# A change to a kernel

A Trainium2 kernel in Tile. Each change is traced through the code before it is run; then its result is given, and at the end why.

## The inputs

From the reference program:

~~~python
D_MODEL = 1024
BATCH = 1
SEQ = 512
DEPTH = 1
HEAD_DIM = 64
RWKV_WIDTH = D_MODEL // 2
RWKV_HEADS = RWKV_WIDTH // HEAD_DIM
DECAY_LORA = 64
ICLR_LORA = 64
RWKV_GN_EPS = 64e-5
NSA_WIDTH = D_MODEL // 4
NSA_HEADS = NSA_WIDTH // HEAD_DIM
N_BRANCH = 3
CMP_BLOCK = 32
CMP_STRIDE = 16
SEL_BLOCK = 64
SEL_TOPK = 16
WINDOW = 512
MEM_LEN = 256
MEM_WIDTH = D_MODEL // 4
MEM_HEADS = 4
MEM_HEAD_DIM = MEM_WIDTH // MEM_HEADS
MIX_WIDTH = RWKV_WIDTH + NSA_WIDTH + MEM_WIDTH
ROPE_THETA = 500000.0
ROPE_DIM = HEAD_DIM // 4
Q_BLOCK = 128
NORM_EPS = 1e-6
NEG_INF = -1e30
FORCE_SCORE = 1e4
RWKV_SIZES = (RWKV_WIDTH, RWKV_WIDTH, RWKV_WIDTH, RWKV_WIDTH, DECAY_LORA, ICLR_LORA)
NSA_SIZES = (NSA_WIDTH, NSA_WIDTH, NSA_HEADS * N_BRANCH) + (HEAD_DIM,) * 6
MEM_SIZES = (MEM_WIDTH, MEM_WIDTH)
RWKV_COLS = sum(RWKV_SIZES)
NSA_COLS = sum(NSA_SIZES)
MEM_COLS = sum(MEM_SIZES)
IN_COLS = RWKV_COLS + NSA_COLS + MEM_COLS
DEPTH_2 = 2
CHUNK = 64
QBLOCK = 128
EPS = 1e-6
SB_DH = 64
def setup_inputs(seed=0):
    out = dict(first_inputs(seed))
    for name, value in second_inputs(seed + 1).items():
        if name != "x":
            out[name + "_2"] = value
    return out
def setup_inputs(seed=0):
    import zlib
    import numpy as np
    out = dict(_drawn_inputs(seed))
    spreads = {}
    factors = {'rwkv_w_up': 8.0,
     'rwkv_k_k': 3.803,
     'rwkv_ln_w': 3.191,
     'rwkv_ln_b': 6.769,
     'nsa_gate_b': 4.463,
     'nsa_out_g': 2.962,
     'mem_out_g': 2.835,
     'ev_norm_2': 3.02,
     'diff_lq1_2': 8.0,
     'diff_subln_2': 5.265,
     'mla_g_cq_2': 8.0,
     'mla_g_ckv_2': 8.0,
     'od_norm_2': 6.231,
     'xa_norm_2': 8.0,
     'xa_mem_norm_2': 8.0,
     'final_norm_2': 2.845}
    for name, (base, spread) in spreads.items():
        noise = np.random.default_rng([zlib.crc32(name.encode()), seed]).standard_normal(out[name].shape)
        drawn = base * np.exp(spread * noise) if base else spread * noise
        out[name] = jnp.asarray(drawn.astype(out[name].dtype))
    for name, factor in factors.items():
        out[name] = (out[name] * factor).astype(out[name].dtype)
    return out
~~~

## The kernel

This version passes the check below. Parts that the changes do not touch are left out, as marked.

~~~python
import itertools
import math
from collections import namedtuple
from contextlib import ExitStack, contextmanager, nullcontext
import numpy as np
import concourse.bass as bass
import concourse.tile as tile
from concourse import mybir
F32 = mybir.dt.float32
F32R = mybir.dt.float32r
BF16 = mybir.dt.bfloat16
AF = mybir.ActivationFunctionType
ALU = mybir.AluOpType
AX = mybir.AxisListType
P = 128
T = 512
D = 1024
NT = 4
KD = 8
CH = 64
NCH = T // CH
MASKED = -float(2.0 ** 100)
EPS = 1e-6
AHEAD = 2
# ... lines 25 to 30 stand in the diff
        "nsa_cmp_k_w2", "nsa_cmp_v_w1", "nsa_cmp_v_w2", "nsa_gate_b", "nsa_out_g", "mem_norm_g",
        "w_mem_kv", "mem_out_g", "w_out", "norm_final_g", "mem_2", "ev_norm_2", "ev_w_in_2",
        "diff_lq1_2", "diff_lk1_2", "diff_lq2_2", "diff_lk2_2", "diff_subln_2", "mla_g_cq_2",
        "mla_w_uq_2", "mla_g_ckv_2", "mla_w_ukv_2", "ev_w_out_2", "od_norm_2", "sb_w_in_2",
        "sb_w_out_2", "xa_norm_2", "xa_mem_norm_2", "xa_wq_2", "xa_wkv_2", "xa_wo_2", "mlp_norm_2",
        "mlp_w1_2", "mlp_w2_2", "final_norm_2"]
_VECS = [("rwkv_mu", 17), ("rwkv_w0", 4), ("rwkv_a0", 4), ("rwkv_k_k", 4), ("rwkv_k_a", 4),
         ("rwkv_r_k", 4), ("rwkv_ln_w", 4), ("rwkv_ln_b", 4), ("nsa_out_g", 2), ("mem_out_g", 2),
         ("norm_in_g", 8), ("mem_norm_g", 8), ("norm_final_g", 8), ("ev_norm_2", 8), ("od_norm_2", 8),
         ("diff_subln_2", 1), ("mla_g_cq_2", 2), ("mla_g_ckv_2", 1),
         ("xa_norm_2", 16), ("xa_mem_norm_2", 16), ("mlp_norm_2", 16), ("final_norm_2", 8)]
def _tables():
    p = np.arange(P)[:, None]
    c = np.arange(P)[None, :]
    out = {}
    out["ident"] = (p == c).astype(np.float32)
    half = np.arange(CH)
    s = (p % CH)
    out["prmask"] = np.concatenate([(s < half[None]), (s <= half[None])], 1).astype(np.float32)
    out["blk2"] = np.concatenate([(p // CH == j) for j in range(2)], 1).astype(np.float32)
    out["qmask"] = np.concatenate([(p % CH // 32 == j) for j in range(2)], 1).astype(np.float32)
    out["seg"] = np.broadcast_to((np.arange(T) % CH != 0), (P, T)).astype(np.float32)
    out["causal"] = np.where(c <= p, 0.0, MASKED).astype(np.float32)
    out["strict"] = np.where(c < p, 0.0, MASKED).astype(np.float32)
    out["chunk"] = np.where((c // CH) <= (p // CH), 0.0, MASKED).astype(np.float32)
    u = np.arange(T)[None, :] - 3 * P
    out["dist"] = np.where((np.arange(T)[None, :] - 3 * P) // CH <= p // CH, -np.abs(p - u) * 8.0,
                           MASKED).astype(np.float32)
    blk = 16 * np.arange(32)[None, None, :] + 31
    tt = (np.arange(NT)[None, :, None] * P + np.arange(P)[:, None, None])
    ok = (blk <= tt) & (np.arange(32)[None, None, :] < 31)
    out["cmpmask"] = ok.reshape(P, NT * 32).astype(np.float32)
    def rope(theta, h):
        inv = (np.float32(theta) ** (-np.arange(h, dtype=np.float32) / np.float32(h))).astype(np.float32)
        ang = (np.arange(T, dtype=np.float32)[:, None] * inv[None, :]).astype(np.float32).astype(np.float64)
        a = np.concatenate([np.cos(ang), np.sin(ang)], 1).astype(np.float32)
        return a.reshape(NT, P, 2 * h).transpose(1, 0, 2).reshape(P, NT * 2 * h)
    out["ropen"] = rope(500000.0, 8)
    out["ropem"] = rope(10000.0, 32)
    return out
def tile_kernel(ctx, tc, a, cst, cols, out, dbg=None):
    nc = tc.nc
    PSUM = bass.MemoryType.PSUM
    V, S, G, PE = nc.vector, nc.scalar, nc.gpsimd, nc.tensor
    NF, NX = (dbg or {}).get("npg", (17, 24))
    def tap(name, ap):
        if dbg is not None and name in dbg:
# ... lines 78 to 80 left out
    wpool = ctx.enter_context(tc.tile_pool(name="wpool", bufs=2))
    pages = ctx.enter_context(tc.tile_pool(name="pages", bufs=1))
    ps_acc = ctx.enter_context(tc.tile_pool(name="ps_acc", bufs=1, space=PSUM))
    far = ctx.enter_context(tc.tile_pool(name="far", bufs=1, space=bass.MemoryType.DRAM))
    banks = ctx.enter_context(tc.tile_pool(name="banks", bufs=2, space=PSUM))
    def ps_a():
        return ps_acc.tile([P, 512], F32, name="acc", tag="acca")
# ... lines 88 to 90 left out
    def acc_ps():
        side[0] += 1
        return (ps_a, ps_b)[side[0] % 2]()
    def ps_r():
        return banks.tile([P, 512], F32, name="psr", tag="psr")
    def ps_c():
# ... lines 97 to 100 left out
    def of(*kinds):
        turn[0] += 1
        return kinds[turn[0] % len(kinds)]()
    def ps_x():
        return of(ps_r, ps_c, ps_f)
    def ps_any():
        return of(ps_r, ps_c, ps_f, acc_ps)
# ... lines 108 to 111 left out
        t_ = pages.tile([P, 2, T], dt, name=name, tag="py", bufs=10)
# ... lines 113 to 119 left out
    pf, ph, pe, pe1, pet, pot, pss, psq, prb, pcs, pvs, pft, pft1, pyb, pwk, pwt, pyn, pcl, pnk, pmp, pmo, pxh = map(
        page, ("pf", "h", "e", "e1", "et", "o", "ss", "sq", "rb", "c", "vs", "ft", "ft1", "yb", "wk", "wt", "yn", "cl", "nk", "mp", "mo", "xh"))
    def pgr(name, new):
        return (new(name + "h", F32R), new(name + "l", F32R))
# ... lines 124 to 126 left out
    def space(name, side, *kinds, wides=0, mem=0):
        with tc.tile_pool(name=name, bufs=1, side=side, reuse_waits="tile") as pool:
            for *ks, n in kinds:
                for k in ks:
                    role[k] = paged(pool, ks[0], n)
            if wides:
                role["wide"] = lambda name: pool.tile([P, 1024], F32, name=name, tag="wide", bufs=wides)
            if mem:
                role["mem"] = lambda name: pool.tile([P, 256], F32, name=name, bufs=1)
            yield
    def second_pages():
        role.clear()
        ctx.enter_context(space("second", "left", ("pf", NX), ("h", 16), ("e", "e1", 6), ("et", 4), ("o", 4),
# ... lines 140 to 170 left out
    def run(g):
        for _ in g:
            pass
    def last_matmul():
        return next(i for i in reversed(nc.cur_bb.bb.instructions) if i.engine == mybir.EngineType.PE)
    def weave(g, n, *others):
        z = [0] * len(others)
        for i, _ in enumerate(g):
            for q, (o, m, queued) in enumerate(others):
                while z[q] < m and z[q] * n <= i * m:
                    with tc.issue_after(last_matmul()) if queued else nullcontext():
                        next(o, None)
                    z[q] += 1
        for o, _, _ in others:
            run(o)
    def stow(src, name):
        dst = far.tile([P, T], F32, name="far_" + name)
        nc.sync.dma_start(out=dst, in_=src)
        return dst
    def fetch(src, new, name):
        dst = new(name)
        nc.sync.dma_start(out=dst, in_=src)
        return dst
# ... lines 194 to 202 left out
        raw = wpool.tile(shape, F32, name="wraw", tag="wraw", bufs=2)
        for sel, src in loads:
            nc.sync.dma_start(out=sel(raw), in_=src)
        hi = wpool.tile(shape, F32R, name="whi", tag="whi", bufs=2)
# ... lines 207 to 209 left out
    def wunit(W, k0, nk, c0, w):
        rows = lambda k, n, c, w_: W[k * P:(k + n) * P, c:c + w_].rearrange("(k p) c -> p k c", p=P)
        if isinstance(c0, tuple):
            wh = w // len(c0)
            return wsplit([P, nk, w], [(lambda r, i=i: r[:, :, i * wh:(i + 1) * wh], rows(k0, nk, c, wh))
                                       for i, c in enumerate(c0)])
        return wsplit([P, nk, w], [(lambda r: r, rows(k0, nk, c0, w))])
    def proj_T(W, c0, w, X, evac, N=T, k0=0, bank=acc_ps, pre=()):
        nk = len(X)
# ... lines 219 to 223 left out
        for c, cw in parts:
            nm = cw // P
            accs = [bank() for _ in range(nm)]
            for u in range(0, nk, 4):
                hi, lo = pre[u // 4] if pre else wunit(W, k0 + u, 4, c, cw)
                for m in range(nm):
                    for k in range(4):
# ... lines 231 to 233 left out
                        for i, (l_, r_) in enumerate(((hi, xh), (hi, xl), (lo, xh))):
                            PE.matmul(accs[m][:, :N], l_[:, k, mc], r_[:, :N], start=(kk == 0 and i == 0),
                                      stop=(kk == nk - 1 and i == 2))
                    if u + 4 == nk:
# ... lines 238 to 240 left out
    def proj_N(W, c0, w, X, evac, ntok=NT, k0=0, bank=acc_ps):
        nk = len(X)
        for c in range(0, w, 256):
            cw = min(256, w - c)
            units = [wunit(W, k0 + u, 4, c0 + c, cw) for u in range(0, nk, 4)]
            for t in range(ntok):
                acc = bank()
                ts_ = slice(t * P, (t + 1) * P)
                for kk in range(nk):
                    hi, lo = units[kk // 4]
                    xh, xl = X[kk]
                    for i, (l_, r_) in enumerate(((xh, hi), (xh, lo), (xl, hi))):
                        PE.matmul(acc[:, :cw], l_[:, ts_], r_[:, kk % 4, :], start=(kk == 0 and i == 0),
                                  stop=(kk == nk - 1 and i == 2))
                evac(t, c, cw, acc[:, :cw])
                yield
    def proj_wide(W, c0, w, X, evac):
        nk = len(X)
        accs = [bank() for bank in (acc_ps, ps_f) for _ in range(2)]
        for u in range(0, nk, 2):
            hi, lo = wunit(W, u, 2, c0, w)
            for t in range(NT):
                ts_ = slice(t * P, (t + 1) * P)
                for k in range(2):
                    xh, xl = X[u + k]
                    for i, (l_, r_) in enumerate(((xh, hi), (xh, lo), (xl, hi))):
                        PE.matmul(accs[t][:, :w], l_[:, ts_], r_[:, k], start=(u + k == 0 and i == 0),
                                  stop=(u + k == nk - 1 and i == 2))
                if u + 2 == nk:
# ... lines 270 to 272 left out
        V.tensor_scalar(dst, src, scale, eps, op0=ALU.mult, op1=ALU.add)
        return G.tensor_tensor(out=dst, in0=dst, in1=mhalf[:, :dst.shape[1]], op=ALU.pow)
    xT = []
    class Norm:
# ... lines 277 to 294 left out
        def part(self, j):
            self.h.append(pgr("h", ph))
            split(xT[j], self.h[j][0], self.h[j][1], self.gain[:, j:j + 1])
        def totals(self, ss):
            pt = ps_r()
# ... lines 300 to 307 left out
        def broadcast(self, rn):
            pb = ps_r()
# ... lines 310 to 350 left out
    def out_proj(W, X, nm):
# ... lines 352 to 354 left out
        yield from proj_T(W, 0, D, X, evac, bank=ps_any)
    def softmax_map(ps, E, sm, scale=1.0):
        nm = small.tile([P, 1], F32, name="nm", tag="nm")
        V.tensor_reduce(nm, ps, axis=AX.X, op=ALU.max, negate=True)
# ... lines 359 to 401 left out
        V.scalar_tensor_tensor(out=d4[:, :, 1], in0=s3, scalar=scale, in1=d4[:, :, 0].bitcast(F32), op0=ALU.mult,
                               op1=ALU.subtract)
    def whole_v(dst, po, hs, os_):
        S.copy(dst[hs], po[os_])
        V.tensor_tensor(out=dst[hs], in0=po[hs], in1=dst[hs], op=ALU.add)
# ... lines 407 to 410 left out
    held = []
# ... lines 412 to 422 left out
    def mem_norm(name, gname, g0, res, bank=acc_ps, new=pf):
# ... lines 424 to 426 left out
        for q in range(KD // 2):
# ... lines 428 to 430 left out
            hp = pgr("mh", new)
# ... lines 432 to 457 left out
        yield
    def late_constants():
        V.tensor_copy(identb, ident)
        for n in ("causal", "strict", "chunk"):
            off, w = cols[n]
            m = pe("mask")[:, :P]
            nc.sync.dma_start(out=m, in_=cst[:, off:off + w])
            V.tensor_copy(maskb[n], m)
        e = []
        for i in (1, 2):
            lql = pe("lam")
            lq, lk = lql[:, :64], lql[:, 64:128]
            for t_, n in ((lq, f"diff_lq{i}_2"), (lk, f"diff_lk{i}_2")):
                src = a[n]
                nc.sync.dma_start(out=t_, in_=bass.AP(tensor=src.tensor, offset=src.offset, ap=[[0, P], [1, 64]]))
            d_ = small.tile([P, 1], F32, name=f"ld{i}", bufs=1)
            V.scalar_tensor_tensor(out=lq, in0=lq, scalar=1.0, in1=lk, op0=ALU.mult, op1=ALU.mult, accum_out=d_)
            e_ = small.tile([P, 1], F32, name=f"le{i}", bufs=1)
            S.activation(e_, d_, AF.Exp)
            e.append(e_)
        V.tensor_tensor(out=lam, in0=e[0], in1=e[1], op=ALU.subtract)
        V.tensor_scalar(lam, lam, lam_init, None, op0=ALU.add)
    def first_block():
        Y = [None] * KD
        mp, np_, late = {}, {}, []
        with space("first", "left", ("pf", "e", "o", NF - 1), ("vs", 4)), space("yb", "right", ("yb", 4)):
            with space("proj", "right", ("h", 16), ("rb", 1)):
                with space("pu", "left", ("u", 2), wides=1):
                    with space("feat", "left", ("ft", "ss", "sq", 6), ("ft1", 6), ("c", 3)):
                        W, nrm, pre = a["w_in"][0], [], []
                        nm = Norm("norm_in_g", 0, (G, V))
                        def start(j):
                            nm.part(j)
                            if j % 4 == 0:
                                pre.append(wunit(W, j, 4, 2048, 128))
                        load_x(start)
                        h = nm.h
                        def norms():
                            for j in range(KD):
                                nm.square(nm.ss, j, xT[j])
                            nrm.extend(nm.finish())
                        lora = pcs("lora")
                        run(shifted(h, nrm, W, 2048, 128, [lora], [16], norms, pre, ps_f))
                        xT.clear()
# ... lines 502 to 518 stand in the diff
            load_x()
        second_pages()
        nm = Twice("norm_final_g", "ev_norm_2")
        run(out_proj(a["w_out"][0], Y, nm))
        return nm
    def by_row(dst, rb):
        def evac(m, ps):
            V.tensor_tensor(out=dst[m], in0=ps, in1=rb[:, :ps.shape[1]], op=ALU.mult)
        return evac
    def by_token(dst, rn, eng="a"):
        def evac(t, c, w, ps):
            if eng == "a":
                S.activation(dst(t, c, w), ps, AF.Copy, scale=rn[:, t:t + 1])
            else:
                V.tensor_scalar(dst(t, c, w), ps, rn[:, t:t + 1], None, op0=ALU.mult)
        return evac
    def shifted(h, nrm, W, c0, w, dst, mus, before=None, pre=(), bank=acc_ps):
        def evac(m, ps):
            if before:
                before()
            raw = px("raw")
            V.tensor_tensor(out=raw, in0=ps, in1=nrm[1], op=ALU.mult)
            df = px("df")
            G.tensor_tensor(out=df[:, 1:], in0=raw[:, :T - 1], in1=raw[:, 1:], op=ALU.subtract)
            S.mul(df[:, 0:1], raw[:, 0:1], -1.0)
            V.scalar_tensor_tensor(out=dst[m], in0=df, scalar=vcol("rwkv_mu", mus[m]), in1=raw, op0=ALU.mult,
                                   op1=ALU.add)
        yield from proj_T(W, c0, w, h, evac, bank=bank, pre=pre)
    Rwkv = namedtuple("Rwkv", "pairs inverse gates chunks")
    def rwkv(h, nrm, W, lora, Y):
        NB = 4
        b4 = lambda t_: t_.rearrange("p (b c) -> p b c", b=NB)
        c3 = lambda t_: t_.rearrange("p (c t) -> p c t", t=CH)
        seg, prm = load_const("seg", pcs), load_const("prmask")
        blk2, qm = load_const("blk2"), load_const("qmask")
        hv = small.tile([P, 4, 4], F32, name="hv", bufs=1)
        hw0, ha0, hka, oka = (hv[:, i] for i in range(4))
        v4 = lambda n: vec[:, VO[n]:VO[n] + 4]
        V.tensor_scalar(hw0, v4("rwkv_w0"), 0.5, None, op0=ALU.mult)
        V.tensor_scalar(ha0, v4("rwkv_a0"), 0.5, None, op0=ALU.mult)
        V.tensor_scalar(hka, v4("rwkv_k_a"), 0.5, None, op0=ALU.mult)
        V.tensor_scalar(oka, v4("rwkv_k_a"), -0.5, 1.0, op0=ALU.mult, op1=ALU.add)
        up = pcs("lora_up")
        nc.sync.dma_start(out=up[0:64, :], in_=a["rwkv_w_up"][0])
        nc.sync.dma_start(out=up[64:128, :], in_=a["rwkv_a_up"][0])
# ... lines 564 to 577 left out
        KB, AR, vs, bo, pc, gt = [], [], [], [], [], []
        def pairs():
            rkv = []
            def project(j):
                rT, kT, vT = px("rT"), px("kT"), pvs("vT")
                yield from shifted(h, nrm, W, (512 + j * P, j * P), 256, [kT, rT], [4 + j, j])
                yield from shifted(h, nrm, W, 1024 + j * P, P, [vT], [8 + j])
                rkv.append((rT, kT, vT))
            def features(j):
                rT, kT, vT = rkv[j]
                bank, new = ((ps_r, pft), (ps_c, pft1))[j % 2]
# ... lines 589 to 625 left out
                kb, ar = (pages.tile([P, NCH, 2, CH], F32, name=n, tag="py", bufs=10) for n in ("kb", "ar"))
# ... lines 627 to 654 left out
            run(project(0))
            for j in range(4):
                if j < 3:
                    run(project(j + 1))
                yield from features(j)
        def gates():
            gt.extend(px("gT") for _ in range(4))
            yield from shifted(h, nrm, W, 1536, 512, gt, [12, 13, 14, 15])
            for j in range(4):
                gate_silu2(gt[j], px)
                gt[j] = stow(gt[j], "gt")
# ... lines 666 to 669 left out
        def inverse():
            Ld = wide("Ld").rearrange("p (i j) -> p i j", j=32)
            V.transpose(out=Ld, in_=Ud)
            Xf = wide("Xd")
            Xd = Xf.rearrange("p (c i) -> p c i", i=32)
            G.memset(Xf, 0.0)
            G.memset(Xf[:, ::33], 1.0)
            yield
            tmp = wide("Xt").rearrange("p (c i) -> p c i", i=32)
            for i in range(31):
                for eng, c0, c1 in ((V, 0, min(i + 1, CUT)), (G, CUT, i + 1)):
                    if c0 < c1:
                        n = (slice(None), slice(c0, c1), slice(i + 1, 32))
                        sh = [P, c1 - c0, 31 - i]
                        eng.tensor_tensor(out=tmp[n], in0=Xd[:, c0:c1, i, None].to_broadcast(sh),
                                          in1=Ld[:, None, i + 1:, i].to_broadcast(sh), op=ALU.mult)
                        eng.tensor_tensor(out=Xd[n], in0=Xd[n], in1=tmp[n], op=ALU.add)
                yield
            Ys = wide("Ys").rearrange("p (i b) -> p i b", b=32)
            V.transpose(out=Ys, in_=Xd.rearrange("p c i -> p i c"))
            Xs = wide("Xs").rearrange("p (c b) -> p c b", b=32)
            V.transpose(out=Xs, in_=Xd)
            for j in range(4):
                bs = slice(8 * j, 8 * j + 8)
                yb = pyb("Yb").rearrange("p (b x i) -> p b x i", x=2, i=32)
                V.tensor_tensor(out=yb, in0=Ys[:, :, bs].rearrange("p i b -> p b i")[:, :, None].to_broadcast(
                    [P, 8, 2, 32]), in1=qm[:, None, :, None].to_broadcast([P, 8, 2, 32]), op=ALU.mult)
                u3 = U12[j // 2][:, 256 * (j % 2):256 * (j % 2) + 256].rearrange("p (b t) -> p b t", t=32)
                pl = (ps_r, ps_c)[j % 2]().rearrange("p (x b t) -> p x b t", x=2, t=32)
                Lx = page("lx")("Lx")[:, :256].rearrange("p (b t) -> p b t", t=32)
                for hh in range(2):
                    q0, q1 = slice(64 * hh, 64 * hh + 32), slice(64 * hh + 32, 64 * hh + 64)
                    for b in range(8):
                        PE.matmul(pl[q1, 0, b], u3[q0, b], Xs[q0, :, 8 * j + b], start=True, stop=True)
                    S.copy(Lx[q1], pl[q1, 0])
                for hh in range(2):
                    q0, q1 = slice(64 * hh, 64 * hh + 32), slice(64 * hh + 32, 64 * hh + 64)
                    for b in range(8):
                        PE.matmul(pl[q0, 1, b], Lx[q1, b], Ys[q1, :, 8 * j + b], start=True, stop=True)
                    S.activation(yb[q0, :, 1], pl[q0, 1], AF.Copy, scale=-1.0)
                Yb.append(yb.rearrange("p b x i -> p b (x i)"))
        order = [(j + i, g) for j in (0, 2) for g in range(2) for i in range(2)]
        def prep(it):
            j, g = order[it]
            bank = ps_r
# ... lines 715 to 765 left out
        def scan(it):
            j, g = order[it]
            MM, Kn, VS, WT, Gn = wk.pop(it)
            bank = ps_c()
# ... lines 770 to 796 left out
            S.copy(ys[j][:, 256 * g:256 * g + 256], bank[:, 256:])
        def close(j):
            y3 = c3(ys[j])
            mean = small.tile([P, NCH], F32, name="gmean", tag="gmean")
            V.tensor_reduce(mean, y3, axis=AX.X, op=ALU.add)
            V.tensor_scalar(mean, mean, 1.0 / CH, None, op0=ALU.mult)
            yc = pcl("yc")
            V.tensor_tensor(out=c3(yc), in0=y3, in1=mean[:, :, None].to_broadcast([P, NCH, CH]), op=ALU.subtract)
            rs = heads_rs(c3(yc), NCH, CH, 64e-5, pcl)
            V.tensor_tensor(out=c3(yc), in0=c3(yc), in1=rs[:, :, None].to_broadcast([P, NCH, CH]), op=ALU.mult)
            yT = pcl("yT")
            for g_ in range(2):
                pt = b4(ps_r())
                for bi in range(NB):
                    PE.transpose(pt[0:64, bi], c3(yc)[:, 4 * g_ + bi], ident)
                for hs in H:
                    V.tensor_scalar(c3(yT)[hs, 4 * g_:4 * g_ + 4], pt[0:64, :, hs], vcol("rwkv_ln_w", j)[hs],
                                    vcol("rwkv_ln_b", j)[hs], op0=ALU.mult, op1=ALU.add)
            bv = pcl("bv")
            V.tensor_tensor(out=bv, in0=vs[j], in1=head_bcast(bo[j], bv, ps_r), op=ALU.mult)
            G.tensor_tensor(out=yT, in0=yT, in1=bv, op=ALU.add)
            V.scalar_tensor_tensor(out=yT, in0=yT, scalar=0.5, in1=fetch(gt[j], pcl, "gtb"), op0=ALU.mult, op1=ALU.mult)
            tap(f"y_{j}", yT)
            Y[j] = ypair("y")
            split(yT, Y[j][0], Y[j][1])
        def chunks():
            for it in range(AHEAD):
                yield from prep(it)
            for it in range(8):
                yield from scan(it)
                if it + AHEAD < 8:
                    yield from prep(it + AHEAD)
                if order[it][1]:
                    close(order[it][0])
                    yield
        return Rwkv(pairs, inverse, gates, chunks)
    def gate_silu2(x_, new):
        th = new("th")
        S.activation(th, x_, AF.Tanh, scale=0.5)
        V.scalar_tensor_tensor(out=x_, in0=th, scalar=1.0, in1=x_, op0=ALU.add, op1=ALU.mult)
    def gated_out(o, sg, late, y0, gname, oT):
        for q in range(2):
            pt = ps_f()
            for z in range(4):
                PE.transpose(pt[:, z * P:(z + 1) * P], oT[z % 2][:, (2 * q + z // 2) * P:(2 * q + z // 2 + 1) * P], ident)
# ... lines 842 to 848 stand in the diff
    def gated_nat(o, sg, late, y0, gname):
        for q in range(2):
            o3 = o[q].rearrange("p (a c) -> p a c", c=64)
            rs = heads_rs(o3, 8, 64, EPS, pf)
            G.tensor_tensor(out=o3, in0=o3, in1=rs[:, :, None].to_broadcast([P, 8, 64]), op=ALU.mult)
            V.scalar_tensor_tensor(out=o[q], in0=o[q], scalar=0.5, in1=fetch(sg[q], pf, "sgb"), op0=ALU.mult, op1=ALU.mult)
            tap(f"{gname}_{q}", o[q])
        yield
        late.append((o, y0, gname))
    def late_features(late, Y):
        for o, y0, gname in late:
            for i in range(2):
                Y[y0 + i] = ypair("y")
                to_feature([o[t // 2][:, (t % 2) * 256 + i * P:(t % 2) * 256 + (i + 1) * P] for t in range(NT)],
                           Y[y0 + i], vcol(gname, i), ps_f)
                yield
    def half(pages, t):
        return pages[t // 2][:, (t % 2) * 256:(t % 2) * 256 + 256]
    def nsa_proj(h, nrm, W, res):
        q = [pf("nq") for _ in range(2)]
        sg = [pf("nsg") for _ in range(2)]
        kv = [pf("nkv") for _ in range(NT)]
        yield from proj_N(W, 2176, 512, h, by_token(lambda t, c, w: half((q, sg)[c // 256], t), nrm[0]))
        yield from proj_wide(W, 2688, 396, h, by_token(lambda t, c, w: kv[t][:, :w], nrm[0]))
        for i in range(2):
            gate_silu2(sg[i], pe)
            sg[i] = stow(sg[i], "nsg")
        res.update(q=q, sg=sg, kv=kv)
    def nsa(proj, late):
        qn, sg, kv = proj["q"], proj["sg"], proj["kv"]
        gb = small.tile([P, 12], F32, name="ngb", bufs=1)
        src = a["nsa_gate_b"]
        nc.sync.dma_start(out=gb, in_=bass.AP(tensor=src.tensor, offset=src.offset, ap=[[0, P], [1, 12]]))
        gs = small.tile([P, NT, 4, 3], F32, name="ngs", bufs=1)
        gs2 = gs.rearrange("p t h b -> p t (h b)")
        for t in range(NT):
            V.tensor_tensor(out=gs2[:, t], in0=kv[t][:, 0:12], in1=gb, op=ALU.add)
        S.activation(gs2, gs2, AF.Tanh, scale=0.5)
        V.tensor_scalar(gs2, gs2, 0.5, 0.5, op0=ALU.mult, op1=ALU.add)
        yield
        pt = ps_f()
        for t in range(NT):
            PE.transpose(pt[:, t * P:(t + 1) * P], kv[t][:, 12:140], ident)
        odds = pf("odds")
# ... lines 893 to 959 left out
            V.tensor_tensor(out=sc[:, :, hd], in0=sc[:, :, hd], in1=ci, op=ALU.add)
        sc2 = scp.rearrange("p (a c) -> p a c", c=32)
        mx = small.tile([P, 16], F32, name="cmx", bufs=1)
        V.tensor_reduce(mx, sc2, axis=AX.X, op=ALU.max)
        V.tensor_tensor(out=sc2, in0=sc2, in1=mx[:, :, None].to_broadcast([P, 16, 32]), op=ALU.subtract)
        S.activation(scp, scp, AF.Exp)
        for hd in range(4):
            V.tensor_tensor(out=sc[:, :, hd], in0=sc[:, :, hd], in1=cm, op=ALU.mult)
        sm = small.tile([P, 16], F32, name="csm", bufs=1)
        V.tensor_reduce(sm, sc2, axis=AX.X, op=ALU.add)
        V.tensor_scalar(sm, sm, 1e-30, None, op0=ALU.max)
        V.reciprocal(sm, sm)
        V.tensor_tensor(out=sm, in0=sm, in1=gs.rearrange("p t h b -> p (t h) b")[:, :, 0], op=ALU.mult)
        o = [pmo("no") for _ in range(2)]
        def oat(t):
            return o[t // 2][:, (t % 2) * 256:(t % 2) * 256 + 256].rearrange("p (h d) -> p h d", d=64)
        for t in range(NT):
            pt = ps_f()
            PE.transpose(pt[:, :P], scp[:, t * P:(t + 1) * P], ident)
            ct = pet("cT")
            S.copy(ct[:, :P], pt[:, :P])
            po = ps_f()
            PE.matmul(po[:, :256], ct[:, :P], vc[:, :256], start=True, stop=True)
            V.tensor_tensor(out=oat(t), in0=po[:, :256].rearrange("p (h d) -> p h d", d=64),
                            in1=sm[:, 4 * t:4 * t + 4, None].to_broadcast([P, 4, 64]), op=ALU.mult)
        yield
        rp = load_const("ropen").rearrange("p (t c) -> p t c", t=NT)
        tmp = small.tile([P, 4, 4, 8], F32, name="rtmp", bufs=1)
        for t in range(NT):
            for src_, nh in ((half(qn, t), 4), (kv[t][:, 140:204], 1), (kv[t][:, 268:332], 1)):
                s4 = src_.rearrange("p (h d) -> p h d", d=64)
                co = rp[:, t, None, 0:8].to_broadcast([P, nh, 8])
                si = rp[:, t, None, 8:16].to_broadcast([P, nh, 8])
                tm = [tmp[:, i, 0:nh] for i in range(4)]
                x1, x2 = s4[:, :, 0:8], s4[:, :, 8:16]
                for tt_, (x_, y_) in zip(tm, ((x1, co), (x2, si), (x2, co), (x1, si))):
                    G.tensor_tensor(out=tt_, in0=x_, in1=y_, op=ALU.mult)
                G.tensor_tensor(out=x1, in0=tm[0], in1=tm[1], op=ALU.subtract)
                G.tensor_tensor(out=x2, in0=tm[2], in1=tm[3], op=ALU.add)
        yield
        qr = [pnk("nqr", F32R) for i in range(4)]
        q_transposed((qr[:2], qr[2:]), lambda d_, p_: stack_q(p_, d_, 0.125))
        kr = {}
        for n, c0 in (("s", 140), ("w", 268)):
            pt = ps_f()
            for t in range(NT):
                PE.transpose(pt[0:64, t * P:(t + 1) * P], kv[t][:, c0:c0 + 64], ident)
            kr[n] = pgr("nk" + n, pmp)
            for hh in range(2):
                S.copy(kr[n][0][H[hh]], pt[0:64])
                V.tensor_tensor(out=kr[n][1][H[hh]], in0=pt[0:64], in1=kr[n][0][H[0]].bitcast(F32), op=ALU.subtract)
        yield
        for br, (n, c0) in enumerate((("s", 204), ("w", 332))):
            for t in range(NT):
                n_ = (t + 1) * P
                for hd in range(4):
                    ps = of(ps_f, ps_f, ps_a)
                    stacked_qk(ps, qr[hd], *kr[n], t, max(n_, 256))
                    PE.matmul(ps[:, t * P:n_], identb, maskb["causal"], start=False, stop=True)
                    E = pe("E")
                    sm = column("sm")
                    softmax_map(ps[:, :n_], E[:, :n_], sm)
                    rc = column("rc")
                    V.reciprocal(rc, sm)
                    V.tensor_tensor(out=rc, in0=rc, in1=gs[:, t, hd, 1 + br:2 + br], op=ALU.mult)
                    po = times_v(ps, E, t + 1, lambda k: kv[k][:, c0:c0 + 64], 64,
                                 None)
                    V.scalar_tensor_tensor(out=oat(t)[:, hd], in0=po, scalar=rc, in1=oat(t)[:, hd], op0=ALU.mult,
                                           op1=ALU.add)
                    yield
        yield from gated_nat(o, sg, late, 4, "nsa_out_g")
    def memory_kv(res):
        M = {}
        yield from mem_norm("mem", "mem_norm_g", 0, M)
        hm, mrn, mrb = M["h"], M["rn"], M["rb"]
        kh = [pf("mkh", F32R) for _ in range(2)]
        kl = [pf("mkl", F32R) for _ in range(2)]
        vn = [pf("mvn", F32R) for _ in range(2)]
        half_ = lambda t_, i: t_[:, 256 * i:256 * i + 256]
        def k_evac(m, ps):
            kf = pf("mkf")[:, :256]
            V.tensor_tensor(out=kf, in0=ps, in1=mrb[:, :256], op=ALU.mult)
            stack_k(kf, [half_(kh[m], i) for i in range(2)], [half_(kl[m], i) for i in range(2)])
        yield from proj_T(a["w_mem_kv"][0], 0, 256, hm, k_evac, N=256)
        yield from proj_N(a["w_mem_kv"][0], 256, 256, hm, lambda t, c, w, ps: stack_v(ps, vn[t], 4, mrn[:, t:t + 1]),
                          ntok=2)
        res.update(kh=[half_(kh[i // 2], i % 2) for i in range(4)], kl=[half_(kl[i // 2], i % 2) for i in range(4)], vn=vn)
    def memory_q(h, nrm, W, res):
        q = [pmp("mq", F32R) for _ in range(4)]
        gt = [pf("mgt") for _ in range(2)]
        qsc = small.tile([P, NT], F32, name="mqsc", bufs=1)
# ... lines 1051 to 1061 stand in the diff
            Es = [pe("mE") for _ in range(2)]
            for t in range(NT):
                ps = ps_f()
                stacked_qk(ps, q[hd], kh[hd], kl[hd], t, 256, stop=True)
                E = half(Es, t)
                sm, rc = column("sm"), column("rc")
                softmax_map(ps[:, :256], E, sm, qsc[:, t:t + 1])
# ... lines 1069 to 1075 stand in the diff
                    PE.transpose(pt[:, t * P:(t + 1) * P], half(Es, t)[:, k * P:(k + 1) * P], ident)
                eh, el = pgr("mET", pet)
                split(pt, eh, el)
                vk = vn[k][:, hd * P:(hd + 1) * P]
                if k:
                    PE.matmul(po[0:64], vk[:, 0:64], el, start=False, stop=False)
                PE.matmul(po, vk, eh, start=k == 0, stop=k == 1)
                if not k:
                    PE.matmul(po[0:64], vk[:, 0:64], el, start=False, stop=False)
                yield
            whole_v(oT[hd // 2], po, hs, H[1 - hd % 2])
        yield from gated_out(o, gt, late, 6, "mem_out_g", oT)
    def rope_natural(src, nh, t, rp):
        co = rp[:, t, None, 0:32].to_broadcast([P, nh, 32])
        si = rp[:, t, None, 32:64].to_broadcast([P, nh, 32])
        tmp = pf("rm").rearrange("p (i h d) -> p i h d", i=4, d=32)
        tm = [tmp[:, i, 0:nh] for i in range(4)]
        x1, x2 = src[:, :, 0:32], src[:, :, 32:64]
        for tt_, (x_, y_), eng in zip(tm, ((x1, co), (x2, si), (x2, co), (x1, si)), (V, V, G, G)):
            eng.tensor_tensor(out=tt_, in0=x_, in1=y_, op=ALU.mult)
        V.tensor_tensor(out=x1, in0=tm[0], in1=tm[1], op=ALU.subtract)
        G.tensor_tensor(out=x2, in0=tm[2], in1=tm[3], op=ALU.add)
    def even_mixer(nm, nxt, kv0):
        W = a["ev_w_in_2"][0]
        rn, rb = nm.finish()
        h = nm.h
        Y = [None] * KD
        load_const("dist")
        load_const("ropem")
        rp = K["ropem"].rearrange("p (t c) -> p t c", t=NT)
        distr = pcs("distr", F32R)
        S.copy(distr, K["dist"])
        identr = pcs("identr", F32R)
        for hd in range(4):
            S.activation(identr[:, hd * P:(hd + 1) * P], ident, AF.Copy, scale=2.0 ** (-2.0 * (hd + 1)))
        Q, KH, KL = [], [], []
        avn = [x_ for _ in range(2) for x_ in pair("avn")]
        cn = [pf("cn") for _ in range(NT)]
        run(proj_wide(W, 1536, 448, h, by_token(lambda t, c, w: cn[t][:, :w], rn)))
        release()
        def diff_proj(i):
            def new(n):
                return [x_ for _ in range(n // 2) for x_ in ypair("aqk")] if i else [pf("aqk", F32R) for _ in range(n)]
            KH.extend(new(4))
            KL.extend(new(4))
# ... lines 1121 to 1129 left out
            yield from proj_T(W, tuple(c + 256 * i + P * m for c in (0, 512) for m in range(2)), 512, h, evac)
            yield from proj_N(W, 1024 + 256 * i, 256, h, by_token(
# ... lines 1132 to 1167 left out
        L = {}
        def mla_proj():
# ... lines 1170 to 1175 left out
            cqT = [pgr("cq", pf) for i in range(2)]
# ... lines 1177 to 1179 left out
            ckT = pgr("ck", pf)
            to_feature([cn[t][:, 256:384] for t in range(NT)], ckT, vcol("mla_g_ckv_2"), acc_ps)
            kr = L["kr"] = pgr("kr", pf)
# ... lines 1183 to 1185 left out
            for hh in range(2):
                S.copy(kr[0][H[hh]], pt[0:64])
                V.tensor_tensor(out=kr[1][H[hh]], in0=pt[0:64], in1=kr[0][H[0]].bitcast(F32), op=ALU.subtract)
# ... lines 1189 to 1235 left out
        def mla_attention():
            qnT, knT, qr, kr, vn = (L[n] for n in ("qnT", "knT", "qr", "kr", "vn"))
            sc_ = 192.0 ** -0.5
            for hd in range(4):
                o = pot("lo")
                for t in range(NT):
                    n_ = (t + 1) * P
                    ps = ps_x()
                    stacked_qk(ps, qr[hd], kr[0], kr[1], t, max(n_, 256))
                    PE.matmul(ps[:, :n_], qnT[hd][:, t * P:(t + 1) * P], knT[hd][:, :n_], start=False, stop=False)
                    PE.matmul(ps[:, t * P:n_], identb, maskb["chunk"], start=False, stop=True)
                    E = pe("lE")
# ... lines 1248 to 1260 left out
        run(diff_proj(0))
        run(diff_attention((0, 1)))
        run(diff_proj(1))
        run(mla_proj())
        run(diff_attention((2, 3)))
# ... lines 1266 to 1268 left out
        run(mla_attention())
        run(kv)
        release()
        nx = nxt()
        run(out_proj(a["ev_w_out_2"][0], Y, nx))
        return nx
    def odd_mixer(nm, nxt, kv1):
        W = a["sb_w_in_2"][0]
# ... lines 1277 to 1282 left out
        V.tensor_scalar(qsc2, rn, 0.125, None, op0=ALU.mult)
        zero = pcs("zero")
        V.memset(zero, 0.0)
        def sb_proj(gq, R):
            n1, n2 = (pss, psq) if gq % 2 else (pf, pf)
            R["v"] = vn = [(pot if gq % 2 else pf)("svn", F32R) for _ in range(NT)]
            R["k"] = kh = [pf("skh", F32R) for _ in range(4)]
            R["l"] = kl = [n("skl", F32R) for n in (n2, n2, pf, pf)]
            R["q"] = qs = [n1("sqs", F32R) for _ in range(4)]
# ... lines 1292 to 1300 left out
            yield from proj_T(W, 256 * gq, 256, h, q_evac, bank=bank)
            yield from proj_T(W, 1024 + 256 * gq, 256, h, k_evac, bank=bank)
            yield from proj_N(W, 2048 + 256 * gq, 256, h, v_evac, bank=bank)
        def sb_attention(gq, R):
            qs, kh, kl, vn = (R[n] for n in "qklv")
            for pr in range(2):
                yf = prb("yf")
                for i in range(2):
                    hs = H[i]
                    po = ps_f()
                    for t0 in (0, 2):
                        B = []
                        for t in (t0, t0 + 1):
                            n_ = (t + 1) * P
                            ps = of(ps_r, ps_c)
# ... lines 1316 to 1327 left out
                        yield from times_vt(po, t0, B, lambda k: vn[k][:, 256 * pr + P * i:256 * pr + P * i + P])
                    whole_v(yf, po, hs, H[1 - i])
# ... lines 1330 to 1332 left out
        def times_vt(po, t0, B, v):
            for k0 in range(0, t0 + 2, 2):
                pt = of(ps_r, ps_c)
# ... lines 1336 to 1341 left out
                for k in (k0, k0 + 1):
# ... lines 1343 to 1346 left out
                    if k:
                        PE.matmul(po[0:64, ts_], vk[:, 0:64], el[:, es], start=False, stop=False)
                    PE.matmul(po[:, ts_], vk, eh[:, es], start=k == 0, stop=k == t0 + 1)
                    if not k:
                        PE.matmul(po[0:64, ts_], vk[:, 0:64], el[:, es], start=False, stop=False)
                yield
        R = [{} for _ in range(4)]
        run(sb_proj(0, R[0]))
        kv = iter(()) if 1 in EARLY_KV else cross_kv(1, kv1)
        for gq in range(4):
# ... lines 1357 to 1359 left out
            run(sb_attention(gq, R[gq]))
            run(sb_proj(gq + 1, R[gq + 1]) if gq < 3 else kv)
        release()
        nx = nxt()
        run(out_proj(a["sb_w_out_2"][0], Y, nx))
        return nx
    mem2 = {}
    def cross_kv(i, res, early=False):
# ... lines 1368 to 1370 left out
        W = a["xa_wkv_2"][i]
        for n in "kv":
            res[n] = []
        def evac(n, half_, ps):
# ... lines 1375 to 1381 left out
            if early and half_:
                res[n][-1] = stow(res[n][-1], "x" + n)
        units = [(n, g, u) for n in "kv" for g in range(4) for u in range(2)]
        load = lambda n, g, u: wunit(W, 4 * u, 4, (n == "v") * D + 256 * g, 256)
# ... lines 1386 to 1414 left out
    def cross(i, kv, nm, nxt):
# ... lines 1416 to 1420 left out
        V.tensor_scalar(qsc, rn, 0.0625, None, op0=ALU.mult)
        def xa_proj(hd, R):
            R["q"] = q = [pgr("xq", pf) for _ in range(2)]
            yield from proj_T(a["xa_wq_2"][i], 256 * hd, 256, h, lambda m, ps: split(ps, *q[m]),
                              bank=acc_ps if hd else ps_any)
        def xa_attention(hd, R):
            q, (k_, v_) = R["q"], (pgr("xs", pot) for _ in range(2))
            for src, dst in ((kT[hd], k_), (vn[hd], v_)):
                split(fetch(src, pf, "xkv") if i in EARLY_KV else src, *dst)
            three = ((0, 0), (0, 1), (1, 0))
            Es = []
            for t in range(NT):
                ps = of(ps_r, ps_c)
# ... lines 1434 to 1444 left out
            for z in range(2):
                pt = of(ps_r, ps_c)
                for t in range(NT):
                    PE.transpose(pt[:, t * P:(t + 1) * P], Es[t][:, z * P:(z + 1) * P], ident)
                ET.append(pgr("xET", pet))
                split(pt, *ET[z])
            yield
            for m in range(2):
                po = ps_f()
                for z in range(2):
                    for n, (vi, ei) in enumerate(three):
                        PE.matmul(po, v_[vi][:, 256 * z + m * P:256 * z + (m + 1) * P], ET[z][ei],
                                  start=z == n == 0, stop=z == 1 and n == 2)
                Y[2 * hd + m] = ypair("y")
                split(po, *Y[2 * hd + m])
                yield
        R = [{} for _ in range(4)]
        run(xa_proj(0, R[0]))
        for hd in range(4):
            run(xa_attention(hd, R[hd]))
            if hd < 3:
                run(xa_proj(hd + 1, R[hd + 1]))
        release()
        nx = nxt()
        run(out_proj(a["xa_wo_2"][i], Y, nx))
        return nx
    def mlp(i, nm, nxt):
# ... lines 1472 to 1489 left out
        for g in range(4):
            F = []
            run(up(g, F))
            nx = nxt() if g == 3 else None
            run(down(g, F, nx))
# ... lines 1495 to 1502 left out
    else:
        second_pages()
        load_x()
        late_constants()
# ... lines 1507 to 1551 left out
~~~

## The check

Each version is built for the chip and then run in the instruction-level simulator with its race detector on. The run must end, and the outputs must be finite and agree with the reference within bounds. A version can fail by a data race, a semaphore race, a deadlock, NaN or inf, wrong values, a read of memory that it has not written, or a refusal by the build. The simulator fills memory that was never written with NaN and refuses most reads of bytes that still belong to an earlier tile. Tile gives a tile its slot at its first write; tiles of one tag take their slots in the order in which the code first writes them, while other ready work may be reordered; a deadlock over slots is found when the kernel is built.

## Change 1, to the kernel above

~~~diff
--- before.py
+++ after.py
@@ -25,6 +25,7 @@
 CUT = 12
 EARLY, EARLY0 = 30, 30
 EARLY_KV = (0,)
+FIRST = 14
 FF = 4096
 _INS = ["x", "mem", "norm_in_g", "w_in", "rwkv_mu", "rwkv_w0", "rwkv_w_up", "rwkv_a0", "rwkv_a_up",
         "rwkv_k_k", "rwkv_k_a", "rwkv_r_k", "rwkv_ln_w", "rwkv_ln_b", "nsa_cmp_pos", "nsa_cmp_k_w1",
@@ -502,17 +503,19 @@
                         S.activation(lora[0:64], lora[0:64], AF.Tanh)
                         R = rwkv(h, nrm, W, lora, Y)
                         run(R.pairs())
-                    with space("inv", "left", ("lx", 2), ("et", 4), ("mp", 4), wides=3):
+                    with space("inv", "left", ("lx", 2), wides=3):
                         run(memory_kv(mp))
-                        run(memory_q(h, nrm, W, mp))
-                        weave(R.inverse(), 32, (memory(mp, late), 25, False))
+                        run(R.inverse())
                 blk = space("blk", "left", ("wk", 4), ("wt", 2), ("yn", 2), ("cl", 4), ("mp", 4), ("xh", 8))
                 blk.__enter__()
+                late_constants()
                 run(R.gates())
-                late_constants()
+                chunks = R.chunks()
+                run(itertools.islice(chunks, FIRST))
+                run(memory_q(h, nrm, W, mp))
                 run(nsa_proj(h, nrm, W, np_))
             with space("att", "right", ("nk", 4), ("e", 4), ("et", 4), ("mo", 4)):
-                weave(R.chunks(), 108, (nsa(np_, late), 41, False),
+                weave(chunks, 108 - FIRST, (memory(mp, late), 26, False), (nsa(np_, late), 41, False),
                       (itertools.chain(*(cross_kv(i, kvs[i], True) for i in EARLY_KV)), 133 * len(EARLY_KV), True))
                 run(late_features(late, Y))
             blk.__exit__(None, None, None)
@@ -842,7 +845,7 @@
             p3, o3 = (t_.rearrange("p (a c) -> p a c", c=64) for t_ in (pt, o[q]))
             rs = heads_rs(p3, 8, 64, EPS, pf)
             V.tensor_tensor(out=o3, in0=p3, in1=rs[:, :, None].to_broadcast([P, 8, 64]), op=ALU.mult)
-            V.scalar_tensor_tensor(out=o[q], in0=o[q], scalar=0.5, in1=sg[q], op0=ALU.mult, op1=ALU.mult)
+            V.scalar_tensor_tensor(out=o[q], in0=o[q], scalar=0.5, in1=fetch(sg[q], pf, "sgb"), op0=ALU.mult, op1=ALU.mult)
             tap(f"{gname}_{q}", o[q])
         yield
         late.append((o, y0, gname))
@@ -1051,11 +1054,12 @@
         V.tensor_scalar(qsc, nrm[0], 0.125, None, op0=ALU.mult)
         yield from proj_T(W, 3084, 256, h, lambda m, ps: stack_q(ps, q[2 * m:2 * m + 2]))
         yield from proj_N(W, 3340, 256, h, by_token(lambda t, c, w: half(gt, t), nrm[0]))
+        for i in range(2):
+            gate_silu2(gt[i], pe)
+            gt[i] = stow(gt[i], "mgt")
         res.update(q=q, gt=gt, qsc=qsc)
     def memory(proj, late):
         kh, kl, vn, q, gt, qsc = (proj[n] for n in ("kh", "kl", "vn", "q", "gt", "qsc"))
-        for i in range(2):
-            gate_silu2(gt[i], pe)
         o, oT = pair("mo"), pair("moT")
         for hd in range(4):
             hs = H[hd % 2]
@@ -1069,7 +1073,7 @@
                 V.reciprocal(rc, sm)
                 V.tensor_scalar(E, E, rc, None, op0=ALU.mult)
                 yield
-            po = of(ps_r, ps_c)
+            po = ps_a()
             for k in range(2):
                 pt = ps_f()
                 for t in range(NT):
~~~

### Trace

1. The diff, in order.
   - Constants: `FIRST = 14`.
   - `inv` space: loses `("et", 4)` and `("mp", 4)`. `memory_q` and `memory` leave it, and `R.inverse()` runs alone.
   - `late_constants()` moves ahead of `R.gates()`. It writes `identb`, `maskb`, `lam`.
   - A `chunks` generator runs 14 steps, then `memory_q` runs inside `blk`, then `nsa_proj`.
   - The weave is now `chunks` with n = 94, `memory` with m = 26, `nsa` with m = 41, and cross_kv.
   - `gated_out`: `sg[q]` is fetched from DRAM into a `pf` page.
   - `memory_q`: gates `gt` and stows it. `memory` drops its gating.
   - `memory`: `po` comes from `ps_a()` (tag `acca`) instead of `of(ps_r, ps_c)`.

2. The inverse alone. It uses `wide` (bufs 3), `lx`, `Yb`, `ps_r` and `ps_c`. `Ld`, `Xd`, `Xt`, `Ys`, `Xs` use the same three wide slots as before. `inverse` names neither `pet` nor `pmp`. `memory_kv` allocates from `pf`, and the printed part of `mem_norm` takes `new=pf`. Taking `et` and `mp` out of `inv` therefore strands no printed reader.

3. `late_constants` earlier. It takes `pe("mask")` and `pe("lam")`. Role `e` is at that point the shared pf/e/o role of space `first`, as it was before. `identb` and `maskb` are first read in nsa's attention. The write still precedes every reader, so the move is harmless.

4. The stowed gate. `gate_silu2(gt[i], pe)` writes `gt[i]`, and `stow` DMAs it to a `far` tile of [P, T] F32. `fetch` reads that tile through a new `pf` page in `gated_out`. Both are tracked tiles, so the DRAM write and the later read get a semaphore dependency; the Trainium skill's DMA page says one queue alone would not order them. The `in1` operand is SBUF F32, which VectorE accepts. The name is right as well: `res` carries the `far` tiles and `memory` passes `gt` to `gated_out` as `sg`.

5. Does anything read `h` too late? `memory_q` reads `h` inside `proj`, which closes only after `nsa_proj`. The first 14 chunk steps come after `gates`, so even an early `close` would find `gt[j]`. Nothing is missing here.

6. Where does `mq` live now? `q = [pmp("mq", F32R) for _ in range(4)]`. Role `mp` is set by `blk` with `("mp", 4)`, and the later `att` space lists only nk, e, et, mo. All four `mp` slots are therefore taken by mq[0..3]. They are read by `stacked_qk(ps, q[hd], ...)` in `memory`, so mq[hd] is free only after the t = 3 scores of head hd.

7. Who else takes `mp` in that time? In `nsa`: `kr[n] = pgr("nk" + n, pmp)` for n = "s", "w". `pgr` makes a high and a low page, so four more pages are needed from the same four slots. Earlier, `mq` sat in `inv`'s own `mp`, which was closed before `blk` opened. Now ks.h, ks.l, kw.h and kw.l need mq slots back.

8. The weave by hand. A step z runs at the first i with z·94 ≤ i·m.
   - `memory` yields 4 + 2 = 6 times a head. Scores of head 0 are z = 0..3 (i = 0, 4, 8, 11). Head 1 is z = 6..9 (i = 22, 26, 29, 33). Head 2 is z = 12..15 (i = 44..55). Head 3 is z = 18..21 (i = 66, 69, 73, 76).
   - `nsa` has 2·4·4 = 32 attention yields and one in `gated_nat`. Before attention it has 6, of which four are printed and the rest lie in left-out lines. The `kr` segment is then about z = 5, i = 12. The first "s" attention is about z = 6, i = 14. The first "w" attention is about z = 22, i = 51.
   - The count 26 against 25 yields of `memory` only lets the tail run; `run(o)` would finish it anyway.

9. Is the late release only a delay? At i = 12 the code writes ks.h, which can use mq[0]'s slot after i = 11. Next comes ks.l by `V.tensor_tensor(out=kr[n][1]...)`, which needs a second slot. Only head 1's scores free that one, and they are traced at i = 22..33. Other ready work may be scheduled ahead, so program position alone does not prove a cycle. The needs of head 1 have to be followed.

10. Head 1 needs `Es = [pe("mE") for _ in range(2)]` from tag `e` of `att` (4 slots). The first writes are its softmaxes from i = 22 on. The first nsa `E = pe("E")` is traced at i = 14, before them, in the same tag. Tiles of one tag get their first writes in code order, so nsa's E must be written before head 1's mE. That E comes from `stacked_qk(ps, qr[hd], *kr[n], ...)`, which needs ks.l. The chain is:
    - ks.l waits for mq[1]'s slot.
    - mq[1] waits for all four score products of head 1.
    - Those products need `ps_f` banks. The bank pools have few slots, and each bank is freed by a softmax that writes mE.
    - mE waits behind nsa's E in tag `e`, and E waits for ks.l.

    The nsa score tile also stands ahead of head 1's in its PSUM tag where both use `ps_f`. The ring is closed.

11. Does the result hang on the unseen yields? Suppose ks.l somehow got a slot. kw.l is still the fourth `mp` page and needs the slot of mq[3], read until i = 76, or that of ks.h or ks.l, read until the "s" attention ends. The "w" attention writes its E from about i = 51. Head 3's mE is written from i = 66, behind those E tiles in tag `e`. If kw.l had to wait for mq[3], the same ring would return. `kr` precedes all 32 attention steps, so no placement of the left-out yields puts it past i = 76. Any further `pmp` in the left-out lines would only tighten it.

12. `po = ps_a()`. Tag `acca` is in `ps_acc`, bufs = 1. `po` lives across the yield between k = 0 and k = 1 (head 1: z = 10, 11, i = 37 and 40), and nsa's `of(ps_f, ps_f, ps_a)` may ask for the same bank in between. That nsa score waits for `whole_v`, which waits for k = 1's `pt = ps_f()`. nsa's own later `ps_f` tiles may stand ahead of that `pt`. This is a second possible ring; `times_v` is left out, so it stays open. The matmul order within `po` is unchanged, so its `has_written` behaviour is too.

13. Weighing. Values, operands and DRAM ordering showed no fault. The `mp` pages are over-subscribed: four long-lived mq pages and four kr pages share four slots, while the work that would free mq queues behind the work that needs kr. This is a circular wait over slots, met when the build schedules the kernel. The possible `acca` ring is of the same kind. The forecast is a deadlock found at build.

Verdict before the run: it deadlocks (chance of passing: 7 in 100).

### Result

The version deadlocked.

~~~text
DeadlockException: Deadlock detected!
Tile whi_3102 (needed by I-3104, InstTensorCopy from kernel.py::197) is waiting for a slot of tag 'whi' (without tag= or offset=, a tile's tag is its name) of pool 'wpool' (bufs=2); all of that tag's slots are held by whi_2686, whi_2936.
Tile wraw_3416 (needed by I-3417, InstDMACopy from kernel.py::206) is waiting for a slot of tag 'wraw' (without tag= or offset=, a tile's tag is its name) of pool 'wpool' (bufs=2); all of that tag's slots are held by wraw_3100, wraw_3254.
Tile nksl_3006 (needed by I-3008, InstTensorTensor from kernel.py::1013) is waiting for a slot of tag 'mp' of pool 'blk' (bufs=4); all of that tag's slots are held by mq_1864, mq_1865, mq_1866, nksh_3005.
Tile nh_sq_5141 (needed by I-5142, InstActivation from kernel.py::380) is waiting for a slot of tag 'cl' of pool 'blk' (bufs=4); all of that tag's slots are held by yT_3720, yT_4111, yT_4951, yc_5138.
If the tiles on a line above must be live at the same time, raise bufs= for their tag or give some of them another tag.
  line 1552, in kernel: with tile.TileContext(nc, schedule_with_timeline_sim=True) as tc, ExitStack() as ctx:
~~~

## Trying a fix

Steps 7 and 9 found it: `nksl_3006` waits for a fifth `mp` page in `blk` (bufs=4), whose slots `mq_1864`, `mq_1865`, `mq_1866` and `nksh_3005` hold. In this fix the last reads of the last three mq pages are traced before `kr`, so `memory` has to precede `nsa`.

~~~diff
--- before.py
+++ after.py
@@ -516,5 +516,5 @@
                 run(nsa_proj(h, nrm, W, np_))
             with space("att", "right", ("nk", 4), ("e", 4), ("et", 4), ("mo", 4)):
-                weave(chunks, 108 - FIRST, (memory(mp, late), 26, False), (nsa(np_, late), 41, False),
+                weave(chunks, 108 - FIRST, (itertools.chain(memory(mp, late), nsa(np_, late)), 66, False),
                       (itertools.chain(*(cross_kv(i, kvs[i], True) for i in EARLY_KV)), 133 * len(EARLY_KV), True))
                 run(late_features(late, Y))
~~~

All reads of mq now precede the first `kr` page in code, so four `mp` slots serve both in turn, and `po` no longer spans an nsa score in `acca`. `memory` yields 25 times, plus the m = 41 given for `nsa`, hence 66. No page is added. The remaining risk is `mo` and `moT` in tag `py` (bufs=10) beside eight kb/ar tiles and Y, and left-out lines of `cross_kv` sharing banks or pages with `memory`. Passing is likelier than not. Chance of passing: 77 in 100.

The patched version passed the check.

The run confirms that tracing `memory` ahead of `nsa` ends the deadlock; the patched version was not run on a chip. It cures the fault, but gives up interleaving the two, including the `nsa` segments before `kr`. One wording needs correction: "`memory` has to precede `nsa`" is too strong, since it is enough that the mq readers come before `kr`.

## Why change 1 failed

The deciding rule comes from the check's text and the deadlock message: first writes within a tag follow code order, and a slot is free only when the last use of its holder is done. A wait is harmless while that last use can still run without the waiting tile. Before the change `mq` sat in `inv`'s own `mp`, closed before `blk` opened, so `kr` found the four slots of `blk` empty.

On a chip. The build stops while the instructions are being ordered, so no program exists and nothing reaches a chip.

The trace in hindsight. Steps 6, 7 and 9 decided it. The woven indices recount: head 1 scores at i = 22, 26, 29, 33, `kr` at about 12, first "w" attention at about 51.

Step 10 closed the ring through tag `e`, which the message does not list. A shorter path is possible: the "s" transposes' `pt = ps_f()` stays live until the low page is written, and the "w" `pt` can take the other bank. That rests on `ps_f` having two banks, and its body is left out; the message lists no PSUM tag either. So the message shows the wait for `mp`, while what holds back the mq readers is inferred. Its lines on `whi`, `wraw` and `cl` are probably consequences of the same stall: the patch leaves those pools as they are and the version builds.

Steps 8 and 11 rested on left-out yields; the count 66 is 25 + 41 and proves nothing about them, since `run(o)` finishes any tail. Step 12's `acca` ring is not in the message. The patched version keeps `po = ps_a()` but ends `memory` before `nsa` is traced, so that interleaving is gone.

To carry over. When a change makes two interleaved pieces of work share a tag, count the pages that both hold at once, and check whether the work that frees them must come, by data, tag, PSUM bank or engine order, behind the work that waits for them.
